# A change to a kernel

A Trainium2 kernel in Tile. Each change is traced through the code before it is run; then its result is given, and at the end why.

## The inputs

From the reference program:

~~~python
D_MODEL = 1024
BATCH = 1
SEQ = 512
DEPTH = 1
N_MEM = 256
EPS = 1e-6
ML_HEADS = 4
ML_QK_DIM = 128
ML_V_DIM = D_MODEL // ML_HEADS
ML_CHUNK = 64
ML_QK_W = ML_HEADS * ML_QK_DIM
ML_V_W = ML_HEADS * ML_V_DIM
FX_HEADS = 8
FX_HEAD_DIM = D_MODEL // FX_HEADS
FX_BLOCK = 128
FX_W = FX_HEADS * FX_HEAD_DIM
XA_HEADS = 4
XA_HEAD_DIM = D_MODEL // XA_HEADS
N_GROUPS = 4
EXPERTS_PER_GROUP = 8
N_EXPERTS = N_GROUPS * EXPERTS_PER_GROUP
TOP_K = 2
D_EXPERT = D_MODEL // 2
IN_SPLITS = (ML_QK_W, ML_QK_W, ML_V_W, ML_V_W, ML_HEADS, ML_HEADS,
             FX_W, FX_W, FX_W, FX_HEADS, D_MODEL, D_MODEL)
D_IN = 2 * ML_QK_W + 2 * ML_V_W + 2 * ML_HEADS + 3 * FX_W + FX_HEADS + 2 * D_MODEL
kernel_name = 'hybrid_mlstm_fox_hmoe_block'
_drawn_inputs = setup_inputs
def setup_inputs(seed: int = 0) -> dict:
    key = jax.random.key(seed)
    ks = jax.random.split(key, 32)
    f32 = jnp.float32
    L = DEPTH
    def nrm(k, shape, scale):
        return jax.random.normal(k, shape, f32) * scale
    def gain(k, shape):
        return 1.0 + 0.05 * jax.random.normal(k, shape, f32)
    return {
        'x': nrm(ks[0], (BATCH, SEQ, D_MODEL), 1.0),
        'mem': nrm(ks[1], (BATCH, N_MEM, D_MODEL), 1.0),
        'g_mix': gain(ks[2], (L, D_MODEL)),
        'w_in': nrm(ks[3], (L, D_MODEL, D_IN), D_MODEL ** -0.5),
        'b_ml_i': nrm(ks[4], (L, ML_HEADS), 0.1),
        'b_ml_f': jnp.linspace(3.0, 6.0, ML_HEADS, dtype=f32) + nrm(ks[5], (L, ML_HEADS), 0.1),
        'b_fx_f': jnp.linspace(1.0, 5.0, FX_HEADS, dtype=f32) + nrm(ks[6], (L, FX_HEADS), 0.1),
        'b_gate_ml': nrm(ks[7], (L, D_MODEL), 0.02),
        'b_gate_fx': nrm(ks[8], (L, D_MODEL), 0.02),
        'g_ml_head': gain(ks[9], (L, ML_V_W)),
        'w_proj_ml': nrm(ks[10], (L, ML_V_W, D_MODEL), ML_V_W ** -0.5),
        'w_proj_fx': nrm(ks[11], (L, FX_W, D_MODEL), FX_W ** -0.5),
        'w_out': nrm(ks[12], (L, D_MODEL, D_MODEL), D_MODEL ** -0.5),
        'g_xq': gain(ks[13], (L, D_MODEL)),
        'g_xmem': gain(ks[14], (L, D_MODEL)),
        'w_xq': nrm(ks[15], (L, D_MODEL, D_MODEL), D_MODEL ** -0.5),
        'w_xkv': nrm(ks[16], (L, D_MODEL, 2 * D_MODEL), D_MODEL ** -0.5),
        'w_xo': nrm(ks[17], (L, D_MODEL, D_MODEL), D_MODEL ** -0.5),
        'g_moe': gain(ks[18], (L, D_MODEL)),
        'w_rg': nrm(ks[19], (L, D_MODEL, N_GROUPS), D_MODEL ** -0.5),
        'b_rg': nrm(ks[20], (L, N_GROUPS), 0.01),
        'w_re': nrm(ks[21], (L, D_MODEL, N_EXPERTS), D_MODEL ** -0.5),
        'b_re': nrm(ks[22], (L, N_EXPERTS), 0.01),
        'w_gate': nrm(ks[23], (L, N_EXPERTS, D_MODEL, D_EXPERT), D_MODEL ** -0.5),
        'w_up': nrm(ks[24], (L, N_EXPERTS, D_MODEL, D_EXPERT), D_MODEL ** -0.5),
        'w_down': nrm(ks[25], (L, N_EXPERTS, D_EXPERT, D_MODEL), D_EXPERT ** -0.5),
        'g_final': gain(ks[26], (D_MODEL,)),
    }
def setup_inputs(seed=0):
    import zlib
    import numpy as np
    out = dict(_drawn_inputs(seed))
    spreads = {}
    factors = {'b_ml_i': 64.0,
     'b_gate_ml': 5.953,
     'b_gate_fx': 6.421,
     'g_xq': 3.392,
     'g_xmem': 4.158,
     'b_rg': 39.07,
     'b_re': 34.312,
     'g_moe': 3.833}
    for name, (base, spread) in spreads.items():
        noise = np.random.default_rng([zlib.crc32(name.encode()), seed]).standard_normal(out[name].shape)
        drawn = base * np.exp(spread * noise) if base else spread * noise
        out[name] = jnp.asarray(drawn.astype(out[name].dtype))
    for name, factor in factors.items():
        out[name] = (out[name] * factor).astype(out[name].dtype)
    return out
~~~

## The kernel

This version passes the check below. Parts that the changes do not touch are left out, as marked.

~~~python
from contextlib import ExitStack
import numpy as np
import concourse.bass as bass
import concourse.tile as tile
from concourse import bacc, bass_utils, mybir
from concourse.masks import make_identity
F32 = mybir.dt.float32
F32R = mybir.dt.float32r
BF = mybir.dt.bfloat16
F16 = mybir.dt.float16
I32 = mybir.dt.int32
U32 = mybir.dt.uint32
AF = mybir.ActivationFunctionType
OP = mybir.AluOpType
AX = mybir.AxisListType
PSUM = bass.MemoryType.PSUM
P = 128
T = 512
NB = T // P
D = 1024
KB = D // P
EPS = 1e-6
XS = 1024.0
FAR = 1.0e6
BIG = 1.0e30
ML_H, ML_DK, ML_DV = 4, 128, 256
FX_H, FX_D = 8, 128
XA_H, XA_D = 4, 256
N_MEM = 256
NG, EPG, NE = 4, 8, 32
DE = 512
CAP = 64
NPAIR = NE // 2
MAXOV = 16
# ... lines 35 to 41 stand in the diff
C_GML, C_GFX = 6160, 7184
class Ctx:
    pass
def emit(ctx, tc, a):
    nc = tc.nc
    V, S, G, TE, SP = nc.vector, nc.scalar, nc.gpsimd, nc.tensor, nc.sync
    consts = ctx.enter_context(tc.tile_pool(name="consts", bufs=1))
    dram = ctx.enter_context(tc.tile_pool(name="dram", bufs=1, space=bass.MemoryType.DRAM))
    accp = ctx.enter_context(tc.tile_pool(name="accp", bufs=4, space=PSUM))
    attp = ctx.enter_context(tc.tile_pool(name="attp", bufs=2, space=PSUM))
    small = ctx.enter_context(tc.tile_pool(name="small", bufs=8))
    def acc():
        return accp.tile([P, 512], F32, name="acc", tag="acc")
    def pss():
        return attp.tile([P, 512], F32, name="pss", tag="s")
    def pso():
        return attp.tile([P, 512], F32, name="pso", tag="o")
    def left(name, bufs=1):
        return tc.tile_pool(name=name, bufs=bufs, side="left", reuse_waits="tile")
    def right(name, bufs=1):
# ... lines 62 to 68 stand in the diff
    V.memset(mhalf, -0.5)
    zc = consts.tile([P, P], F32, name="zc")
    V.memset(zc, 0.0)
    onec = consts.tile([P, 8], F32, name="onec")
    V.memset(onec, 1.0)
    def rpow(v, n=1, p=P):
        r = small.tile([P, n], F32, name="rpow", tag="rpow")
        G.tensor_tensor(r[:p], v, mhalf[:p, 0:1].to_broadcast([p, n]), op=OP.pow)
        return r
    def mm3(out, ah, al, bh, bl, start, stop, **kw):
        TE.matmul(out, ah, bh, start=start, stop=False, **kw)
        TE.matmul(out, ah, bl, start=False, stop=False, **kw)
        TE.matmul(out, al, bh, start=False, stop=stop, **kw)
    wp = None
    wx = []
    def load_w(src, k0, nk, c0, n):
        i = wx[0] if wx else -1
        if wx:
            wx[0] += 1
        pool, nb = (wx[1], 3) if i == 0 else (wp, 3)
# ... lines 89 to 95 stand in the diff
            h = wp.tile([P, 1024], F32R, name="wh", tag="wh", bufs=2)
            l = wp.tile([P, 1024], F32R, name="wl", tag="wl", bufs=2)
        S.activation(h, raw, AF.Copy)
        V.tensor_sub(l, raw, h.bitcast(F32))
        return h.rearrange("p (j n) -> p j n", j=nk), l.rearrange("p (j n) -> p j n", j=nk)
    def drain(g):
        for _ in g:
            pass
    def proj_cols_g(src, c0, hh, hl, ntok, evac):
        ps = [acc(), acc()]
        for k0 in range(0, KB, 4):
            wh, wl = load_w(src, k0, 4, c0, 256)
            for c in range(2):
                for j in range(4):
                    kb = k0 + j
# ... lines 111 to 115 left out
    def proj_cols(*args):
        drain(proj_cols_g(*args))
    class Rows:
        def __init__(self, src, c0, hh, hl, nb, evac):
            self.a = src, c0, hh, hl, nb, evac
            self.ps = [acc() for _ in range(nb // 2)]
        def load(self, k0):
            return load_w(self.a[0], k0, 4, self.a[1], 256)
        def block(self, k0, w, tb):
            _, _, hh, hl, _, _ = self.a
            o = self.ps[tb // 2][:, (tb % 2) * 256:(tb % 2 + 1) * 256]
            ts = slice(tb * P, (tb + 1) * P)
            for j in range(4):
                kb = k0 + j
                mm3(o, hh[kb][:, ts], hl[kb][:, ts], w[0][:, j], w[1][:, j], kb == 0 and tb % 2 == 0,
                    kb == KB - 1 and tb % 2 == 1, skip_group_check=True)
                yield
        def half(self, k0):
            w = self.load(k0)
            for tb in range(self.a[4]):
                yield from self.block(k0, w, tb)
        def done(self):
            for b in range(self.a[4] // 2):
                self.a[5](2 * b, 2, self.ps[b].rearrange("p (b n) -> p b n", b=2))
        def loads(self):
            self.ws = [self.load(k0) for k0 in (0, 4)]
        def of_block(self, tb):
            for h in range(2):
                yield from self.block(4 * h, self.ws[h], tb)
            self.a[5](tb, 1, self.ps[tb // 2].rearrange("p (b n) -> p b n", b=2)[:, tb % 2:tb % 2 + 1])
    def proj_rows(*args):
        r = Rows(*args)
        drain(r.half(0))
        drain(r.half(4))
        r.done()
    def split(h, l, src, scale=None):
        if scale is None:
            S.activation(h, src, AF.Copy)
            V.tensor_sub(l, src, h.bitcast(F32))
        else:
            S.activation(h, src, AF.Copy, scale=scale)
            V.scalar_tensor_tensor(l, src, scale, h.bitcast(F32), op0=OP.mult, op1=OP.subtract)
    def rstd_of(src, pool, n=D):
        junk = pool.tile([P, n], F32, name="junk", tag="junk")
        ss = small.tile([P, 1], F32, name="ss", tag="ss")
        S.activation(junk, src, AF.Square, accum_out=ss)
# ... lines 162 to 168 left out
    def norm_t(src, gb, pool, hh, hl, tb):
# ... lines 170 to 172 left out
        for j0 in range(0, KB, 4):
            pt = pss()
            for j in range(4):
                TE.transpose(pt[:, j * P:(j + 1) * P], xn[:, (j0 + j) * P:(j0 + j + 1) * P], ident)
            ptv = pt.rearrange("p (j t) -> p j t", j=4)
# ... lines 178 to 180 left out
    wp = ctx.enter_context(left("wp"))
# ... lines 182 to 189 left out
    with left("px") as px:
        xts = []
        for tb in range(NB):
            xts.append(px.tile([P, D], F32, name="xt", tag="xt", bufs=4))
# ... lines 194 to 196 left out
        for tb in range(NB):
# ... lines 198 to 204 left out
    def transpose_rows(dst, rows, n):
        pt = pss()
# ... lines 207 to 212 left out
    def gates():
        with left("pg") as pg:
# ... lines 215 to 228 left out
            cs = pg.tile([12, T], F32, name="cs")
# ... lines 230 to 244 left out
    at = s_at.enter_context(left("at"))
# ... lines 246 to 254 left out
    def qk_evac(store, scale=None):
        def f(c, ps):
            h = at.tile([P, T], F32R, name="qkh", tag="qkh" + store[0], bufs=3)
            l = at.tile([P, T], F32R, name="qkl", tag="qkl" + store[0], bufs=3)
            split(h, l, ps, scale)
            store[1].append((h, l))
# ... lines 261 to 295 left out
    def ml_head(hd, q, k, v, th):
# ... lines 297 to 314 left out
        for tb in range(NB):
# ... lines 316 to 323 left out
            ss = small.tile([P, 1], F32, name="hss", tag="hss")
# ... lines 325 to 334 left out
        for c in range(2):
            pt = pso()
# ... lines 337 to 351 left out
    def fx_head(hd, q, k, v, v0):
        bc = bc_row(4 + hd)
        ph, pl = ptile()
        for tb in range(NB):
# ... lines 356 to 371 left out
            pt = pso()
# ... lines 373 to 377 left out
        for sb in range(NB):
            b0 = 4 * sb if sb < 3 else 11
            b1 = 3 * sb + 4
# ... lines 381 to 407 left out
    def done_ml(nb, th, ps):
        V.scalar_tensor_tensor(A[nb], th, 1.0, ps, op0=OP.add, op1=OP.mult)
# ... lines 410 to 418 left out
    x1p = ctx.enter_context(left("x1p"))
    X1a = x1p.tile([P, NB, D], F32, name="x1")
    X1 = [X1a[:, tb] for tb in range(NB)]
    for tb in range(NB):
        SP.dma_start(X1[tb], a["x"][tb * P:(tb + 1) * P, :])
    s_mg = ExitStack()
    mgp = s_mg.enter_context(left("mg"))
    MG = [(mgp.tile([P, T], F32R, name=f"mgh{i}"), mgp.tile([P, T], F32R, name=f"mgl{i}"))
          for i in range(KB)]
    def done_fx(nb, th, ps):
        V.scalar_tensor_tensor(th, th, 1.0, ps, op0=OP.add, op1=OP.mult)
# ... lines 430 to 434 left out
    r2 = ExitStack()
    kvp = r2.enter_context(right("kv"))
    KT = [(kvp.tile([P, N_MEM], F32R, name=f"kth{i}"), kvp.tile([P, N_MEM], F32R, name=f"ktl{i}"))
          for i in range(KB)]
    VM = (kvp.tile([P, 2, D], F32R, name="vmh"), kvp.tile([P, 2, D], F32R, name="vml"))
    def resid_rows(src, hs, hl_, c):
        def ev(tb, n, ps):
            x = X1a[:, tb:tb + n, c * 256:(c + 1) * 256]
            V.tensor_add(x, x, ps)
        return Rows(src, c * 256, hs, hl_, NB, ev)
    xnp = r2.enter_context(right("xn"))
    XH = xnp.tile([P, KB, T], F32R, name="XH")
    XL = xnp.tile([P, KB, T], F32R, name="XL")
# ... lines 448 to 452 left out
    for b in range(2):
        mt = mp.tile([P, D], F32, name="mt", tag="mt", bufs=1)
        SP.dma_start(mt, a["mem"][b * P:(b + 1) * P, :])
        norm_t(mt, gxm, mp, MH, ML, b)
    mh = [MH[:, k] for k in range(KB)]
    mlo = [ML[:, k] for k in range(KB)]
    for c in range(4):
        rw = resid_rows(a["w_out"], [m[0] for m in MG], [m[1] for m in MG], c)
        if c < 3:
            drain(rw.half(0))
            drain(rw.half(4))
            rw.done()
        else:
            rw.loads()
# ... lines 467 to 473 stand in the diff
          for i in range(KB)]
    with right("xq") as xq:
        gxq = bcast_vec(xq, a["g_xq"], "gxq")
        for tb in range(NB):
            norm_t(X1[tb], gxq, xq, XH, XL, tb)
    for c in range(4):
        def ek(i, ps, c=c):
            split(KT[2 * c + i][0], KT[2 * c + i][1], ps)
        proj_cols(a["w_xkv"], c * 256, mh, mlo, N_MEM, ek)
    for c in range(4):
        def ev(b, n, ps, c=c):
            split(VM[0][:, b:b + n, c * 256:(c + 1) * 256], VM[1][:, b:b + n, c * 256:(c + 1) * 256], ps)
        proj_rows(a["w_xkv"], D + c * 256, mh, mlo, 2, ev)
    sm_.close()
    xh = [XH[:, k] for k in range(KB)]
    xl = [XL[:, k] for k in range(KB)]
    oth, otl = [o[0] for o in OT], [o[1] for o in OT]
    sc = XA_D ** -0.5
    with right("xa") as xa, tc.manual_schedule(engines={mybir.EngineType.PE}):
        PTX = [(xa.tile([P, 2, T], F32R, name=f"pxh{i}"), xa.tile([P, 2, T], F32R, name=f"pxl{i}"))
               for i in range(2)]
        def q_proj(hd, qs):
            def eq(i, ps):
# ... lines 497 to 499 left out
                qs.append((h, l))
            return proj_cols_g(a["w_xq"], hd * 256, xh, xl, T, eq)
        def xa_head(hd, qs, fill):
            ph, pl = PTX[hd % 2]
            pts = [pso(), pso()]
            ws = {}
            def scores(tb):
                ts = slice(tb * P, (tb + 1) * P)
                s = pss()
# ... lines 509 to 511 left out
                mx = small.tile([P, 1], F32, name="mx", tag="mx")
                V.reduce_max(mx, s[:, :N_MEM], axis=AX.X)
                V.tensor_scalar(mx, mx, -sc, None, op0=OP.mult)
                sm = small.tile([P, 1], F32, name="sm", tag="sm")
                w = xa.tile([P, N_MEM], F32, name="xw", tag="xw", bufs=3)
                S.activation(w, s[:, :N_MEM], AF.Exp, bias=mx[:, 0:1], scale=sc, accum_out=sm)
                V.reciprocal(sm, sm)
                V.tensor_scalar(w, w, sm[:, 0:1], None, op0=OP.mult)
                ws[tb] = w
            def turn(tb):
                for m in range(2):
                    TE.transpose(pts[m][:, tb * P:(tb + 1) * P], ws[tb][:, m * P:(m + 1) * P], ident)
            scores(0)
            scores(1)
            fill(3)
            turn(0)
            scores(2)
            fill(3)
            turn(1)
            scores(3)
            fill(3)
            turn(2)
            fill(3)
            turn(3)
            for m in range(2):
                split(ph[:, m], pl[:, m], pts[m])
            fill(99)
            for c in range(2):
                o = pss()
                cs = slice(hd * 256 + c * P, hd * 256 + (c + 1) * P)
                for m in range(2):
                    mm3(o, VM[0][:, m, cs], VM[1][:, m, cs], ph[:, m], pl[:, m], m == 0, m == 1)
                split(OT[2 * hd + c][0], OT[2 * hd + c][1], o)
        qs = []
        drain(q_proj(0, qs))
        rows_o = []
        for hd in range(XA_H):
# ... lines 549 to 551 left out
            else:
                def first_halves():
                    for c in range(2):
                        rows_o.append(resid_rows(a["w_xo"], oth, otl, c))
                        yield from rows_o[c].half(0)
                g, per = first_halves(), 2
            def fill(n, g=g, per=per):
                for _ in range(n * per):
                    if next(g, "end") == "end":
                        return
            xa_head(hd, qs, fill)
            qs = nq
        for rw in rows_o:
            drain(rw.half(4))
            rw.done()
    r2.close()
# ... lines 568 to 605 stand in the diff
    G.iota(c.iot, pattern=[[1, T]], base=0, channel_multiplier=0, allow_small_or_imprecise_dtypes=True)
    c.iot64 = rc.tile([P, P], F32, name="iot64")
    G.iota(c.iot64.rearrange("p (a b) -> p a b", a=2), pattern=[[0, 2], [1, 64]], base=0, channel_multiplier=0,
           allow_small_or_imprecise_dtypes=True)
    c.tokn = rc.tile([P, NB], F32, name="tokn")
    G.iota(c.tokn, pattern=[[P, NB]], base=-2 * T, channel_multiplier=1, allow_small_or_imprecise_dtypes=True)
    c.wparts = rc.tile([P, NB, 2, 3], BF, name="wparts")
    c.onesb = rc.tile([P, P], BF, name="onesb")
    V.memset(c.onesb, 1.0)
    c.before = rc.tile([P, P], BF, name="before")
    G.affine_select(c.before, c.onesb, pattern=[[1, P]], compare_op=OP.is_gt, fill=0.0, base=0,
                    channel_multiplier=-1)
    c.Eb = rc.tile([P, NB, 2, NE], BF, name="eb")
    c.Ab = rc.tile([P, NB, NE], BF, name="ab")
    c.rk = rc.tile([P, NB, 2], F32, name="rk")
    c.R = rc.tile([P, NB, 2, P], F16, name="R")
    c.wf = rc.tile([P, NB, 2], F32, name="wf")
    c.gs = rc.tile([P, NB], F32, name="gs")
    c.dv = rc.tile([P, NB], F32, name="dv")
    c.pts = []
    c.code = rc.tile([P, NB, NE], F32, name="code")
    c.G0 = rc.tile([P, NB, P], F16, name="G0")
    c.GA = rc.tile([P, NB, P], F16, name="GA")
    c.tokf = rc.tile([P, NPAIR], F32, name="tokf")
    c.wsl = rc.tile([P, NPAIR], F32, name="wsl")
    return c
def moe(ctx, tc, a, X2, dram, small, acc, pss, pso, left, right, ident, rpow, wp, c, mraw):
    nc = tc.nc
    V, S, G, TE, SP = nc.vector, nc.scalar, nc.gpsimd, nc.tensor, nc.sync
    rc, iot, Eb, Ab, rk, tokf, wsl = c.pool, c.iot, c.Eb, c.Ab, c.rk, c.tokf, c.wsl
    c.XN = mraw.tile([P, 2, NB, D], F16, name="xn16", tag="xn16", bufs=1)
    def hits(out, tmp, code, tb, n=P):
        V.tensor_scalar(tmp[:, tb, :n], iot[:, :n], code[:, 0:1], None, op0=OP.is_equal)
        return V.scalar_tensor_tensor(out[:, tb, :n], iot[:, :n], code[:, 1:2], tmp[:, tb, :n],
                                        op0=OP.is_equal, op1=OP.add).ins
# ... lines 641 to 677 stand in the diff
        i8 = rc.tile([P, 2, 2, 8], U32, name="i8", tag="i8", bufs=1)
        for i in range(2):
            V.max(m8[:, i, 0], lg[:, i, 0:8])
        for i in range(2):
            V.max_index(i8[:, i, 0], m8[:, i, 0], lg[:, i, 0:8])
        gi = rc.tile([P, 2, 1], F32, name="gi", tag="gi", bufs=1)
        V.tensor_copy(gi, i8[:, :, 0, 0:1])
        oh = rc.tile([P, 2, NG], F32, name="oh", tag="oh", bufs=1)
        V.tensor_tensor(oh, iot[:, None, :NG].to_broadcast([P, 2, NG]), gi.to_broadcast([P, 2, NG]), op=OP.is_equal)
        ex = rc.tile([P, 2, NG, EPG], F32, name="ex", tag="ex", bufs=1)
        V.tensor_mul(ex, lg[:, :, 8:].rearrange("p i (g e) -> p i g e", g=NG),
                     oh[:, :, :, None].to_broadcast([P, 2, NG, EPG]))
        es = rc.tile([P, 2, EPG], F32, name="es", tag="es", bufs=1)
        V.reduce_sum(es, ex.rearrange("p i g e -> p i e g"), axis=AX.X)
# ... lines 692 to 695 left out
        idf = ids[h] = rc.tile([P, 2, 2], F32, name="idf", tag="idf", bufs=2)
        V.tensor_copy(idf, i8[:, :, 1, 0:2])
        V.scalar_tensor_tensor(idf, gi.to_broadcast([P, 2, 2]), float(EPG), idf, op0=OP.mult, op1=OP.add)
        V.tensor_tensor(Eb[:, bs], iot[:, None, None, :NE].to_broadcast([P, 2, 2, NE]),
                        idf[:, :, :, None].to_broadcast([P, 2, 2, NE]), op=OP.is_equal)
        V.tensor_add(Ab[:, bs], Eb[:, bs, 0], Eb[:, bs, 1])
    def place(h):
        bs, idf = slice(2 * h, 2 * h + 2), ids[h]
        pr = pso()
        for i in range(2):
            tb = 2 * h + i
            for t2 in range(tb + 1):
                TE.matmul(pr[:, i * NE:(i + 1) * NE], c.before if t2 == tb else c.onesb, Ab[:, t2],
                          start=t2 == 0, stop=t2 == tb)
        jk = rc.tile([P, 2, 2, NE], F32, name="jk", tag="jk", bufs=1)
        V.tensor_mul(jk, Eb[:, bs], pr[:, :2 * NE].rearrange("p (i e) -> p i e", i=2)[:, :, None, :]
                     .to_broadcast([P, 2, 2, NE]))
        V.reduce_sum(rk[:, bs], jk, axis=AX.X)
        cd = rc.tile([P, 2, 2], F32, name="cd", tag="cd", bufs=1)
        V.tensor_scalar(cd, rk[:, bs], CAP - 0.5, FAR, op0=OP.is_gt, op1=OP.mult)
# ... lines 716 to 722 stand in the diff
        rf = small.tile([P, 2, 2], F32, name="rf", tag="rf")
        V.tensor_scalar(rf, rk[:, bs], -FAR, None, op0=OP.add)
        V.tensor_mul(jk, Eb[:, bs], rf[:, :, :, None].to_broadcast([P, 2, 2, NE]))
        V.scalar_tensor_tensor(c.code[:, bs], jk[:, :, 0], FAR, jk[:, :, 1], op0=OP.add, op1=OP.add)
        Vj = rc.tile([P, 2, 2, NE], F16, name="Vj", tag="Vj", bufs=1)
        V.tensor_tensor(c.R[:, bs], c.iot64[:, None, None, :].to_broadcast([P, 2, 2, P]),
                        rk[:, bs, :, None].to_broadcast([P, 2, 2, P]), op=OP.is_equal)
        if not slots:
            slots.append(acc())
        for i in range(2):
            tb = 2 * h + i
            V.tensor_scalar(Vj[:, i], Eb[:, tb], c.tokn[:, tb:tb + 1], None, op0=OP.mult)
            for j in range(2):
                TE.matmul(slots[0][:, :NE], c.R[:, tb, j], Vj[:, i, j], start=(tb == 0 and j == 0),
                          stop=(tb == NB - 1 and j == 1))
# ... lines 738 to 749 stand in the diff
    def first(h):
        if not c.pts:
            c.pts += [pss(), pss()]
        for g, pt in enumerate(c.pts):
            for i in range(4):
                for j in range(4):
# ... lines 756 to 763 stand in the diff
    def __init__(self, *args):
        self.args = args
        (self.ctx, self.tc, self.a, _, _, _, _, _, _, _, self.right, _, _, self.wp, _, self.mraw) = args
        self.mr2 = None
        self.got = {}
        self.order = []
        for p in range(NPAIR):
            e0, e1 = 2 * p, 2 * p + 1
            for w0, w1 in ((0, 1), (1, 0)):
                for h in range(2):
                    self.order += [(e0, w0, h), (e1, w1, h)]
                if w0 == 0 and p:
# ... lines 776 to 786 left out
    def piece(self, src, w, h, kind):
        r, n = ((4, DE), (4, DE), (2, D))[w]
        src = src[:, h * r:(h + 1) * r]
        if kind in "mr":
            pool, nb = (self.mraw, NRAW) if kind == "m" else (self.mr2, 2)
            t = pool.tile([P, r, n], F32, name="mw", tag="mw", bufs=nb)
# ... lines 793 to 795 left out
        for i in range(2):
            t = self.wp.tile([P, r // 2, n], F32, name="mw" + kind, tag="w" + kind, bufs=2)
# ... lines 798 to 800 left out
    def load(self, n):
        for self.n in range(self.n, min(n, len(self.order))):
            e, w, h = self.order[self.n]
            self.got[e, w, h] = self.piece(self.source(e, w), w, h, RING[self.n % len(RING)])
            self.n += 1
    def rows(self, e, w):
        return [*self.got[e, w, 0], *self.got[e, w, 1]]
    def run(self):
        self.mr2 = self.ctx.enter_context(self.right("mr2"))
        run_experts(self, *self.args)
def run_experts(ex, ctx, tc, a, X2, dram, small, acc, pss, pso, left, right, ident, rpow, wp, c, mraw):
    nc = tc.nc
    V, S, G, TE, SP = nc.vector, nc.scalar, nc.gpsimd, nc.tensor, nc.sync
    iot, iot64, Eb, Ab, rk, tokf, wsl = c.iot, c.iot64, c.Eb, c.Ab, c.rk, c.tokf, c.wsl
    wf, onesb = c.wf, c.onesb
    sg = ctx.enter_context(left("sg"))
    gfin = sg.tile([P, D], F32, name="gfin")
    G.dma_start(gfin, a["g_final"].to_broadcast([P, D]))
    def weights():
        wpt = c.wparts
        dn = sg.tile([P, NB], F32, name="dn")
        V.scalar_tensor_tensor(dn, c.dv, 1.0, c.gs, op0=OP.add, op1=OP.mult)
        V.reciprocal(wf[:, :, 0], dn)
        V.tensor_mul(wf[:, :, 1], wf[:, :, 0], c.dv)
# ... lines 825 to 831 left out
        for tb in range(NB):
# ... lines 833 to 846 left out
        for tb in range(NB):
# ... lines 848 to 860 left out
    def stationary(G_, g, n=P, pt=None):
        st = sg.tile([P, 4, n], F32, name="st", tag="st", bufs=4)
        if pt is None:
            pt = pss()
            for j in range(4):
                for i in range(2 * NB):
                    TE.matmul(pt[:, j * n:(j + 1) * n], c.XN[:, i % 2, i // 2, (4 * g + j) * P:(4 * g + j + 1) * P],
                              G_[:, i // 2, :n], start=i == 0, stop=i == 2 * NB - 1)
        V.tensor_mul(st, pt[:, :4 * n].rearrange("p (j t) -> p j t", j=4),
                     c.gsc[:, 4 * g:4 * g + 4, None].to_broadcast([P, 4, n]))
        return st
    def slots_of(p):
        G_ = sg.tile([P, NB, P], F16, name="G", tag="G", bufs=2)
        for tb in range(NB):
            for i in range(2):
                e = 2 * p + i
                G.tensor_scalar(G_[:, tb, i * 64:i * 64 + 64], iot[:, :64], c.code[:, tb, e:e + 1], None,
                                op0=OP.is_equal)
        return G_
    def half(h):
        return slice(h * CAP, (h + 1) * CAP)
    def gate_up(sts, ws, ps):
        for ph in range(2):
            for k in range(KB):
                for h, w in enumerate(ws):
                    i = (ph + h) % 2
                    TE.matmul(ps[i][half(h)], sts[k // 4][:, k % 4, half(h)], w[i][k], start=k == 0, stop=k == KB - 1)
                yield
    def act(ps, r):
        gl = sg.tile([P, DE], F32, name="gl", tag="gl", bufs=1)
        ul = sg.tile([P, DE], F32, name="ul", tag="ul", bufs=1)
        S.activation(gl[:r], ps[0][:r], AF.Silu)
        V.tensor_mul(ul[:r], ps[1][:r], gl[:r])
        return ul
    def turned(ul, r):
        pt = pss()
        for j in range(4):
            TE.transpose(pt[:, j * r:(j + 1) * r], ul[:r, j::4], ident[:r, :r])
        hT = sg.tile([P, 4, r], F32, name="hT", tag="hT", bufs=1)
        S.activation(hT, pt[:, :4 * r].rearrange("p (j t) -> p j t", j=4), AF.Copy)
        return hT
    def down(hT, ws, o):
        for j in range(4):
            for x in range(2):
                for h, w in enumerate(ws):
                    n = (x + h) % 2
                    TE.matmul(o[n][half(h)], hT[:, j, half(h)], w[j][:, n * 512:(n + 1) * 512],
                              start=j == 0, stop=j == 3)
                yield
    def weigh(o, wcol, k=P):
        yh = wp.tile([P, D], F32R, name="yh", tag="wraw", bufs=3)
        yl = wp.tile([P, D], F32R, name="yl", tag="wraw", bufs=3)
        for n in range(2):
            c = slice(n * 512, (n + 1) * 512)
            S.activation(yh[:k, c], o[n][:k], AF.Copy, scale=wcol)
            V.scalar_tensor_tensor(yl[:k, c], o[n][:k], wcol, yh[:k, c].bitcast(F32), op0=OP.mult, op1=OP.subtract)
        return yh, yl
    def places(tokcol, k=P):
        C = sg.tile([P, T], F32R, name="C", tag="C", bufs=2)
        G.tensor_scalar(C[:k], iot[:k], tokcol, None, op0=OP.is_equal)
        return C
    def combine(yh, yl, C, k=P, banks=(pss, pso)):
        for tb in range(NB):
            ts = slice(tb * P, (tb + 1) * P)
            for n in range(2):
                c = slice(n * 512, (n + 1) * 512)
                o = banks[tb % len(banks)]()
                TE.matmul(o, C[:k, ts], yh[:k, c], start=True, stop=False)
                TE.matmul(o, C[:k, ts], yl[:k, c], start=False, stop=True)
                V.tensor_add(X2[tb][:, c], X2[tb][:, c], o)
                yield
    def advance(g, n=99):
        for _ in range(n):
            if g is None or next(g, "end") == "end":
# ... lines 935 to 941 stand in the diff
            ps = [acc(), acc()]
            gu = gate_up(sts, [(ex.rows(e, 0), ex.rows(e, 1)) for e in es], ps)
            if p + 1 < NPAIR:
                G_ = slots_of(p + 1)
            C = places(tokf[:, p:p + 1])
            advance(gu, 4)
            cb = None
            if before:
                hT = turned(before[0], P)
            advance(gu, 4)
            if before:
                o = [pso(), pso()]
# ... lines 954 to 961 left out
            if p + 1 < NPAIR:
                nst.append(stationary(G_, 0))
# ... lines 964 to 966 left out
            if p + 1 < NPAIR:
                nst.append(stationary(G_, 1))
            advance(cb, 4)
            before = act(ps, P), es, C
            sts = nst
        hT = turned(before[0], P)
        o = [pso(), pso()]
        advance(down(hT, [ex.rows(e, 2) for e in before[1]], o))
        C = before[2]
# ... lines 976 to 978 left out
    with tc.If(n_ov > 0):
        with left("ov") as ov:
# ... lines 981 to 984 left out
            for tb in range(NB):
                for j in range(2):
                    jk = ov.tile([P, NE], F32, name="ojk", tag="ojk", bufs=2)
                    bs = small.tile([P, 1], F32, name="obs", tag="obs")
                    V.scalar_tensor_tensor(jk, base, 1.0, Eb[:, tb, j], op0=OP.mult, op1=OP.mult, accum_out=bs)
                    r1 = rk[:, tb, j:j + 1]
                    q = small.tile([P, 1], F32, name="oq", tag="oq")
                    V.tensor_scalar(q, r1, CAP - 0.5, None, op0=OP.is_gt)
                    for k in range(2, T // CAP):
                        V.scalar_tensor_tensor(q, r1, k * CAP - 0.5, q, op0=OP.is_gt, op1=OP.add)
                    rr = small.tile([P, 1], F32, name="orr", tag="orr")
                    V.scalar_tensor_tensor(rr, q, -float(CAP), r1, op0=OP.mult, op1=OP.add)
                    ok = small.tile([P, 1], F32, name="ook", tag="ook")
                    V.tensor_scalar(ok, q, 0.5, None, op0=OP.is_gt)
                    n1 = small.tile([P, 1], F32, name="on1", tag="on1")
                    V.scalar_tensor_tensor(n1, q, -1.0, bs, op0=OP.add, op1=OP.add)
# ... lines 1001 to 1006 left out
                    N1 = ov.tile([P, MAXOV], BF, name="oN", tag="oN", bufs=2)
# ... lines 1008 to 1013 left out
                    first, last = tb + j == 0, tb + j == NB
# ... lines 1015 to 1018 left out
            V.tensor_scalar(s5[:, 3], pv2[:, :MAXOV], 2.0 * T, None, op0=OP.add)
# ... lines 1020 to 1023 left out
            le = ov.tile([P, MAXOV, NE], BF, name="ole")
            V.tensor_tensor(le, inc[:, None, :].to_broadcast([P, MAXOV, NE]),
                            iot[:, :MAXOV, None].to_broadcast([P, MAXOV, NE]), op=OP.is_le)
            ef = ov.tile([P, MAXOV], F32, name="oef")
            V.reduce_sum(ef, le, axis=AX.X)
# ... lines 1029 to 1031 left out
            with tc.For_i(0, n_ov, 1) as it:
                e = nc.values_load(ei[0:1, bass.ds(it, 1)], min_val=0, max_val=NE - 1,
                                   engines=[mybir.EngineType.SP])
                ws = [sum((ex.piece(ex.source(e, w, True), w, h, "m") for h in range(2)), []) for w in range(3)]
# ... lines 1036 to 1038 left out
                for tb in range(NB):
                    c.hits(c.G0, c.GA, ocode[:, tb], tb, CAP)
                V.tensor_scalar(ocode, ocode, -float(CAP), None, op0=OP.add)
                ps = [acc(), acc()]
                advance(gate_up([stationary(c.G0, g, CAP) for g in range(2)], [ws[:2]], ps))
                hT = turned(act(ps, CAP), CAP)
                o = [acc(), acc()]
                advance(down(hT, [ws[2]], o))
                yy = weigh(o, tk[:, 1:2], CAP)
                advance(combine(*yy, places(tk[:, 0:1], CAP), CAP, (pss,)))
    cb = combine(*weigh(o_last, wsl[:, NPAIR - 1:NPAIR]), C, banks=(acc,))
    ss = small.tile([P, NB], F32, name="fss", tag="fss")
    for tb in range(NB):
        advance(cb, 2)
        junk = wp.tile([P, D], F32, name="fj", tag="wh", bufs=2)
        S.activation(junk, X2[tb], AF.Square, accum_out=ss[:, tb:tb + 1])
        v = small.tile([P, 1], F32, name="vv", tag="vv")
        G.tensor_scalar(v, ss[:, tb:tb + 1], 1.0 / D, EPS, op0=OP.mult, op1=OP.add)
        r = rpow(v)
        V.scalar_tensor_tensor(X2[tb], X2[tb], r[:, 0:1], gfin, op0=OP.mult, op1=OP.mult)
        SP.dma_start(a["out"][tb * P:(tb + 1) * P, :], X2[tb])
_NAMES = ["x", "mem", "g_mix", "w_in", "w_gates", "gbias", "vecs", "w_proj_ml", "w_proj_fx",
          "w_out", "g_xq", "g_xmem", "w_xq", "w_xkv", "w_xo", "w_r", "b_r", "w_gate", "w_up",
          "w_down", "g_final"]
def kernel(x, mem, g_mix, w_in, b_ml_i, b_ml_f, b_fx_f, b_gate_ml, b_gate_fx, g_ml_head, w_proj_ml,
           w_proj_fx, w_out, g_xq, g_xmem, w_xq, w_xkv, w_xo, g_moe, w_rg, b_rg, w_re, b_re, w_gate,
           w_up, w_down, g_final):
    f = lambda v: np.asarray(v)
    col = lambda v: f(v).reshape(KB, P).T
    w_in = f(w_in)[0]
    wg = np.zeros((D, 36), np.float32)
    wg[:, 0:4] = w_in[:, 3076:3080]
    wg[:, 4:12] = w_in[:, 6152:6160]
    wg[:, 32:36] = w_in[:, 3072:3076]
    gb = np.zeros((36, 1), np.float32)
    gb[0:4, 0] = f(b_ml_f)[0]
    gb[4:12, 0] = f(b_fx_f)[0]
    gb[32:36, 0] = f(b_ml_i)[0]
    wr = np.concatenate([f(w_rg)[0], np.zeros((D, 8 - NG), np.float32), f(w_re)[0]], axis=1)
# ... lines 1078 to 1088 stand in the diff
    }
    arrs = {k: np.ascontiguousarray(v) for k, v in arrs.items()}
    nc = bacc.Bacc("TRN2", target_bir_lowering=False, num_devices=1)
    aps = {}
    for n in _NAMES:
        aps[n] = nc.dram_tensor(n, arrs[n].shape, F32, kind="ExternalInput").ap()
    aps["out"] = nc.dram_tensor("out", (T, D), F32, kind="ExternalOutput").ap()
    with tile.TileContext(nc, schedule_with_timeline_sim=True) as tc, ExitStack() as ctx:
        emit(ctx, tc, aps)
    r = bass_utils.run_bass_kernel_spmd(nc, [arrs], core_ids=[0])
    return np.asarray(r.results[0]["out"]).reshape(1, T, D)
~~~

## The check

Each version is built for the chip and then run in the instruction-level simulator with its race detector on. The run must end, and the outputs must be finite and agree with the reference within bounds. A version can fail by a data race, a semaphore race, a deadlock, NaN or inf, wrong values, a read of memory that it has not written, or a refusal by the build. The simulator fills memory that was never written with NaN and refuses most reads of bytes that still belong to an earlier tile. Tile gives a tile its slot at its first write; tiles of one tag take their slots in the order in which the code first writes them, while other ready work may be reordered; a deadlock over slots is found when the kernel is built.

## Change 1, to the kernel above

~~~diff
--- before.py
+++ after.py
@@ -35,7 +35,8 @@
 NRAW = 10
 RING = "m m m m m m m m m h l r r m".split()
 NAHEAD = 11
-ROUT = "w0 w1 T0 w2 T1 w34 L0 T2 w3 L1 T3 C0 X0 X1 L2 L3 C1 K0 X2 X3 K1 G0 G1 N0 N1"
+ROUT = ("a0 a1 t00 a2 t01 l00 a3 t02 l01 b0 t03 l02 v b1 l03 b2 b3 e s0 s1 w0 t10 s2 s3 w1 r0 t11 l10 w2 r1 t20 l11 X0 "
+        "w3 r2 t21 l20 g0 X1 r3 t22 l21 g1 C0 t23 l22 l23 K0 g2 g3 C1 X2 K1 X3 G0 G1")
 NR = 8 + NE
 C_MLQ, C_MLK, C_MLV, C_MLO = 0, 512, 1024, 2048
 C_FXQ, C_FXK, C_FXV = 3080, 4104, 5128
@@ -62,7 +63,7 @@
         return tc.tile_pool(name=name, bufs=bufs, side="right", reuse_waits="tile")
     ident = consts.tile([P, P], F32, name="ident")
     make_identity(nc, ident)
-    colsv = consts.tile([P, 32], F32, name="colsv")
+    colsv = consts.tile([P, 40], F32, name="colsv")
     gbias = consts.tile([36, 1], F32, name="gbias")
     hb = consts.tile([P, 16], F32, name="hb")
     mhalf = consts.tile([P, 1], F32, name="mhalf")
@@ -89,7 +90,7 @@
         raw = pool.tile([P, 1024], F32, name="wraw", tag="wraw", bufs=nb)
         SP.dma_start(raw.rearrange("p (j n) -> p j n", j=nk),
                      src[k0 * P:(k0 + nk) * P, c0:c0 + n].rearrange("(j p) n -> p j n", p=P))
-        if i == 3:
+        if i == 2:
             h = wx[1].tile([P, 1024], F32R, name="wh", tag="wraw", bufs=3)
             l = wx[1].tile([P, 1024], F32R, name="wl", tag="wraw", bufs=3)
         else:
@@ -467,7 +468,7 @@
             for tb in range(NB):
                 drain(rw.of_block(tb))
     s_mg.close()
-    rt_ = router_consts(ctx, nc, a, left, colsv[:, 24:32])
+    rt_ = router_consts(ctx, nc, a, left, colsv[:, 24:40])
     s_ot = ExitStack()
     otp = s_ot.enter_context(left("ot"))
     OT = [(otp.tile([P, T], F32R, name=f"oth{i}"), otp.tile([P, T], F32R, name=f"otl{i}"))
@@ -568,38 +569,35 @@
     mraw = ctx.enter_context(right("mraw"))
     wx[:] = [0, s_ot.enter_context(left("wx"))]
     router, experts = moe(ctx, tc, a, X1, dram, small, acc, pss, pso, left, right, ident, rpow, wp, rt_, mraw)
-    rw = resid_rows(a["w_xo"], oth, otl, 2)
-    drain(rw.half(0))
-    drain(rw.half(4))
-    rw.done()
-    rw = resid_rows(a["w_xo"], oth, otl, 3)
-    rw.loads()
-    experts.load(NAHEAD)
-    with tc.manual_schedule(engines={mybir.EngineType.PE}):
-        fill = [rw.of_block(tb) for tb in range(NB)]
-        def go(g, n=99):
-            for _ in range(n):
-                if next(g, "end") == "end":
-                    return
+    rw2, rw3 = (resid_rows(a["w_xo"], oth, otl, c) for c in (2, 3))
+    with tc.manual_schedule(engines={mybir.EngineType.PE, mybir.EngineType.DVE, mybir.EngineType.Activation}):
+        rw2.loads()
+        rw3.ws = [rw3.load(0)]
+        experts.load(NAHEAD)
         for w in ROUT.split():
-            if w[0] == "w":
-                go(fill[int(w[1])], int(w[2:] or 99))
-            elif w[0] == "N":
-                with tc.issue_after(router[-1].after_v):
-                    router["N"](int(w[1]))
+            n = [int(x) for x in w[1:]]
+            if w[0] in "ab":
+                drain(rw2.block(4 * "ab".index(w[0]), rw2.ws["ab".index(w[0])], n[0]))
+            elif w == "e":
+                rw2.done()
+            elif w == "v":
+                rw3.ws.append(rw3.load(4))
+            elif w[0] == "w":
+                drain(rw3.of_block(n[0]))
             else:
-                router[w[0]](int(w[1]))
+                router[w[0]](*n)
     s_ot.close()
     experts.run()
 def router_consts(ctx, nc, a, left, gcol):
     V, S, G, TE, SP = nc.vector, nc.scalar, nc.gpsimd, nc.tensor, nc.sync
     c = Ctx()
     rc = c.pool = ctx.enter_context(left("rc"))
-    c.gsc = rc.tile([P, KB], F32, name="gsc")
-    V.tensor_scalar(c.gsc, gcol, 1.0 / XS, None, op0=OP.mult)
+    gs2 = rc.tile([P, 2, KB], F32, name="gsc")
+    V.tensor_scalar(gs2, gcol.rearrange("p (a j) -> p a j", a=2), 1.0 / XS, None, op0=OP.mult)
+    c.gsc = gs2[:, 0]
     c.wr = rc.tile([P, KB, NR], F32, name="wr")
     SP.dma_start(c.wr, a["w_r"])
-    V.tensor_mul(c.wr, c.wr, c.gsc[:, :, None].to_broadcast([P, KB, NR]))
+    V.tensor_mul(c.wr, c.wr, gs2[:, 1, :, None].to_broadcast([P, KB, NR]))
     c.br = rc.tile([P, NR], F32, name="br")
     G.dma_start(c.br, a["b_r"].to_broadcast([P, NR]))
     c.iot = rc.tile([P, T], F32, name="iot")
@@ -641,37 +639,53 @@
     c.hits = hits
     slots, tTs = [], []
     sq, lgs, m8s, ids = {}, {}, {}, {}
-    def turn(tb):
+    ss = rc.tile([P, NB, 2], F32, name="ss")
+    READY = ((0, 4), (4, 6), (6, 8))
+    def turned(stage, tb):
         if not tTs:
-            tTs.append(mraw.tile([P, 2, KB, P], F32, name="rsc", tag="mw", bufs=NRAW))
-        tT = tTs[0][:, tb % 2]
-        for j0 in range(0, KB, 4):
-            pt = pss()
-            for j in range(4):
-                TE.transpose(pt[:, j * P:(j + 1) * P], X2[tb][:, j0 + j::KB], ident)
-            ptv = pt.rearrange("p (j t) -> p j t", j=4)
-            if j0 == 0:
-                S.activation(tT[:, j0:j0 + 4], ptv, AF.Copy)
-            else:
-                V.tensor_copy(tT[:, j0:j0 + 4], ptv)
-        ss = small.tile([P, 1], F32, name="ss", tag="ss")
-        S.activation(c.XN[:, 0, tb].bitcast(BF), X2[tb], AF.Square, accum_out=ss)
+            tTs.append(mraw.tile([P, 4, 4, P], F32, name="rsc", tag="mw", bufs=NRAW))
+        k0, k1 = READY[stage]
+        if stage == 0:
+            return tTs[0][:, tb]
+        return tTs[0][:, 2 * stage - 2 + tb // 2, tb % 2 * 2:tb % 2 * 2 + 2]
+    def turn(stage, tb):
+        k0, k1 = READY[stage]
+        n = k1 - k0
+        pt = pss()
+        for j in range(n):
+            TE.transpose(pt[:, j * P:(j + 1) * P], X2[tb][:, (k0 + j) * P:(k0 + j + 1) * P], ident)
+        ptv = pt[:, :n * P].rearrange("p (j t) -> p j t", j=n)
+        if stage == 2:
+            V.tensor_copy(turned(stage, tb), ptv)
+        else:
+            S.activation(turned(stage, tb), ptv, AF.Copy)
+    lp = []
+    def logits(stage, tb):
+        if not lp:
+            lp.append(pso())
+        k0, k1 = READY[stage]
+        for k in range(k0, k1):
+            TE.matmul(lp[0][:, tb * NR:(tb + 1) * NR], turned(stage, tb)[:, k - k0], c.wr[:, k],
+                      start=k == 0 and tb == 0, stop=k == KB - 1 and tb == NB - 1, skip_group_check=True)
+    def squares(tb, cs=slice(0, 6 * P), i=0):
+        S.activation(c.XN[:, 0, tb, cs].bitcast(BF), X2[tb][:, cs], AF.Square, accum_out=ss[:, tb, i:i + 1])
+    def rstd(tb):
+        squares(tb, slice(6 * P, D), 1)
         v = small.tile([P, 1], F32, name="vv", tag="vv")
-        V.tensor_scalar(v, ss, 1.0 / (D * XS * XS), EPS / (XS * XS), op0=OP.mult, op1=OP.add)
+        V.tensor_scalar(v, ss[:, tb, 0:1], ss[:, tb, 1:2], D * EPS, op0=OP.add, op1=OP.add)
+        V.tensor_scalar(v, v, 1.0 / (D * XS * XS), None, op0=OP.mult)
         sq[tb] = rpow(v)
     def parts(tb):
-        xh, xl = (c.XN[:, i, tb].rearrange("p (j q) -> p q j", j=KB) for i in range(2))
-        xv = X2[tb].rearrange("p (q j) -> p q j", j=KB)
-        c.after_s = S.activation(xh, xv, AF.Copy, scale=sq[tb][:, 0:1]).ins
+        xh, xl = (c.XN[:, i, tb].rearrange("p (j q) -> p j q", j=KB) for i in range(2))
+        xv = X2[tb].rearrange("p (q j) -> p j q", j=KB)
+        S.activation(xh, xv, AF.Copy, scale=sq[tb][:, 0:1])
         V.scalar_tensor_tensor(xl, xv, sq[tb][:, 0:1], xh, op0=OP.mult, op1=OP.subtract)
-    def logits(tb):
+    def scaled(tb):
         h, i = tb // 2, tb % 2
         if i == 0:
             lgs[h] = rc.tile([P, 2, NR], F32, name="lg", tag="lg", bufs=2)
-        lp = pso()
-        for k in range(KB):
-            TE.matmul(lp[:, :NR], tTs[0][:, i, k], c.wr[:, k], start=k == 0, stop=k == KB - 1)
-        V.scalar_tensor_tensor(lgs[h][:, i], lp[:, :NR], sq[tb][:, 0:1], c.br, op0=OP.mult, op1=OP.add)
+        V.scalar_tensor_tensor(lgs[h][:, i], lp[0][:, tb * NR:(tb + 1) * NR], sq[tb][:, 0:1], c.br,
+                               op0=OP.mult, op1=OP.add)
     def choose(h):
         lg, bs = lgs[h], slice(2 * h, 2 * h + 2)
         m8 = m8s[h] = rc.tile([P, 2, 2, 8], F32, name="m8", tag="m8", bufs=2)
@@ -716,7 +730,7 @@
         V.tensor_add(cd, cd, rk[:, bs])
         V.scalar_tensor_tensor(cd, idf, float(CAP), cd, op0=OP.mult, op1=OP.add)
         for tb in (2 * h, 2 * h + 1):
-            c.after_v = c.hits(c.G0, c.GA, cd[:, tb % 2], tb)
+            hits(c.G0, c.GA, cd[:, tb % 2], tb)
     def numbers(h):
         bs = slice(2 * h, 2 * h + 2)
         jk = rc.tile([P, 2, 2, NE], F32, name="jk", tag="jk", bufs=1)
@@ -738,12 +752,9 @@
             ngm = small.tile([P, 2], F32, name="ngm", tag="ngm")
             S.activation(ngm, m8s[h][:, i, :, 0], AF.Copy, scale=-1.0)
             ge = rc.tile([P, NG], F32, name="ge", tag="ge", bufs=1)
-            gl_ = S.activation(ge, lgs[h][:, i, :NG], AF.Exp, bias=ngm[:, 0:1], accum_out=c.gs[:, tb:tb + 1])
-            last = S.activation(c.dv[:, tb:tb + 1], m8s[h][:, i, 1, 1:2], AF.Exp, bias=ngm[:, 1:2])
+            S.activation(ge, lgs[h][:, i, :NG], AF.Exp, bias=ngm[:, 0:1], accum_out=c.gs[:, tb:tb + 1])
+            S.activation(c.dv[:, tb:tb + 1], m8s[h][:, i, 1, 1:2], AF.Exp, bias=ngm[:, 1:2])
         if h:
-            warm = small.tile([P, 1], F32, name="warm", tag="warm")
-            with tc.issue_after(gl_.ins), tc.issue_after(last.ins):
-                S.activation(warm, c.gs[:, 0:1], AF.Silu)
             for i in range(2):
                 rw = slice(i * 64, i * 64 + 64)
                 V.tensor_scalar(tokf[rw], slots[0][rw, i:NE:2], 2.0 * T, None, op0=OP.add)
@@ -756,8 +767,8 @@
                     tb, k = 2 * h + i // 2, 4 * g + j
                     TE.matmul(pt[:, j * P:(j + 1) * P], c.XN[:, i % 2, tb, k * P:(k + 1) * P], c.G0[:, tb],
                               start=h + i + j == 0, stop=h == 1 and i + j == 6, skip_group_check=True)
-    router = dict(G=first, T=turn, X=parts, L=logits, C=choose, K=place, N=numbers)
-    router[-1] = c
+    router = dict(G=first, X=parts, C=choose, K=place, t=turn, l=logits, s=squares, r=rstd, g=scaled)
+    c.numbers = numbers
     experts = Experts(ctx, tc, a, X2, dram, small, acc, pss, pso, left, right, ident, rpow, wp, c, mraw)
     return router, experts
 class Experts:
@@ -935,7 +946,10 @@
                 return
     ex.load(len(ex.order))
     with tc.manual_schedule(engines={mybir.EngineType.PE}):
-        sts = [stationary(c.G0, g, pt=c.pts[g]) for g in range(2)]
+        with tc.manual_schedule(engines={mybir.EngineType.DVE, mybir.EngineType.Activation}):
+            sts = [stationary(c.G0, g, pt=c.pts[g]) for g in range(2)]
+            for h in range(2):
+                c.numbers(h)
         before = None
         for p in range(NPAIR):
             es = (2 * p, 2 * p + 1)
@@ -1078,11 +1092,12 @@
     arrs = {
         "x": f(x)[0], "mem": f(mem)[0], "g_mix": f(g_mix), "w_in": w_in,
         "w_gates": wg.reshape(KB, P, 36).transpose(1, 0, 2), "gbias": gb,
-        "vecs": np.concatenate([col(g_ml_head), col(b_gate_ml), col(b_gate_fx), f(g_moe).reshape(P, KB)], axis=1),
+        "vecs": np.concatenate([col(g_ml_head), col(b_gate_ml), col(b_gate_fx), f(g_moe).reshape(P, KB),
+                                col(g_moe)], axis=1),
         "w_proj_ml": f(w_proj_ml)[0], "w_proj_fx": f(w_proj_fx)[0], "w_out": f(w_out)[0],
         "g_xq": f(g_xq), "g_xmem": f(g_xmem), "w_xq": f(w_xq)[0], "w_xkv": f(w_xkv)[0],
         "w_xo": f(w_xo)[0],
-        "w_r": wr.reshape(P, KB, NR),
+        "w_r": wr.reshape(KB, P, NR).transpose(1, 0, 2),
         "b_r": np.concatenate([f(b_rg), np.full((1, 8 - NG), -3.0e38, np.float32), f(b_re)], axis=1),
         "w_gate": f(w_gate)[0], "w_up": f(w_up)[0], "w_down": f(w_down)[0],
         "g_final": f(g_final)[None],
~~~

### Trace

1. The hunks in order.
   - `ROUT` becomes a finer list.
   - `colsv` grows from 32 to 40 columns.
   - `load_w` takes its h/l tiles from `wx[1]` at `i == 2` instead of 3.
   - `router_consts` receives columns 24:40.
   - The w_xo tail and the router run under one manual schedule of PE, DVE and Activation. w_xo column groups 2 and 3 become `rw2` and `rw3`.
   - `gsc` becomes `gs2` [P,2,8].
   - `turn`, `logits`, `rstd`, `parts` and `scaled` are rewritten. Tile `rsc` becomes [P,4,4,P], and one PSUM tile `lp` serves all logits.
   - The `after_*` edges and the `warm` activation go.
   - `numbers` moves to `run_experts`, after `stationary`.
   - The host changes `vecs` and `w_r`.

2. Host layouts. `vecs` has 8+8+8+8+8 = 40 columns, matching `colsv`. The load of `colsv` is in left-out lines; if it names the whole tile, the shapes agree. Columns 24:32 hold `f(g_moe).reshape(P, KB)`, that is g[p*8+j]; columns 32:40 hold `col`, g[j*128+p]. The view `"p (a j) -> p a j"` puts the first at `gs2[:,0]` and the second at `gs2[:,1]`. `w_r` is now [p,k,n] = wr[k*128+p], so it needs the second, and gets `gs2[:, 1]`. `turn` transposes contiguous columns (k0+j)*128, so partition p of block k is feature k*128+p. These agree.

3. Does XN still match the expert weights with `c.gsc`? Before, `parts` wrote xh viewed "p (j q) -> p q j" from X2 viewed "p (q j)": XN position j*128+q held feature q*8+j. Now xh is "p (j q) -> p j q" and xv is `X2[tb].rearrange("p (q j) -> p j q")`, indexed [p,j,q] = feature q*8+j. Position j*128+q holds the same feature; only iteration order differs. `c.gsc` as g[p*8+j] still fits.

4. Logit scale. `c.wr` carries g/XS. `rstd` forms (ss0+ss1+D*EPS)/(D*XS²), equal to the old ss/(D*XS²)+EPS/XS²; rpow gives XS*rstd. `V.tensor_scalar(v, ss[:, tb, 0:1], ss[:, tb, 1:2], D * EPS, ...)` mixes a pointer scalar and an immediate, as VectorE permits. The squares cover columns 0:768 and 768:1024, and write junk into XN[:,0,tb], which `parts` later rewrites. XN is F16 and BF is also two bytes, so the bitcast fits.

5. `rsc`: 4*4*128 F32 = 2048 elements, the same as 2*8*128, so the "mw" slot size is unchanged. Stage 0 for tb uses [:,tb], the whole of plane tb. Stage 1 uses plane 0 + tb//2, and stage 2 uses plane 2 + tb//2, each in half tb%2. So t10 overwrites plane 0 half 0, t11 plane 0 half 1, t12 and t13 plane 1, t20 and t21 plane 2, t22 and t23 plane 3. Are earlier readers traced first?

6. Running ROUT exactly: a0 a1 t00 a2 t01 l00 a3 t02 l01 b0 t03 l02 v b1 l03 b2 b3 e s0 s1 w0 t10 s2 s3 w1 r0 t11 l10 w2 r1 t20 l11 X0 w3 r2 t21 l20 g0 X1 r3 t22 l21 g1 C0 t23 l22 l23 K0 g2 g3 C1 X2 K1 X3 G0 G1. All l0x precede t10. But stages 1 and 2 name t10, t11, then t20, t21, t22, t23: t12, t13, l12 and l13 never appear. Does the token order permit another reading? `n = [int(x) for x in w[1:]]` gives `turn(stage, tb)`; t20 is stage 2, tb 0, and t23 is stage 2, tb 3. So for tb 2 and 3, k = 4 and 5 would be missing from the logits.

7. The alternative reading, with stages as column groups that become final at different times, must be checked against READY = ((0,4),(4,6),(6,8)). Stage 0, features 0:512, is final after w_xo groups 0 and 1. Stage 1, 512:768, is final after `e` (`rw2.done()`). Stage 2, 768:1024, is final for tb after w{tb}. All three stages must run for each of four tb, which is 12 t and 12 l. The printed list holds t: 00,01,02,03,10,11,20,21,22,23, ten in all; l: 00,01,02,03,10,11,20,21,22,23, ten in all.

8. Recounting against the diff's line breaks: the first string ends "... w1 r0 t11 l10 w2 r1 t20 l11 X0 " and the second begins "w3 r2 t21 l20 g0 X1 r3 t22 l21 g1 C0 t23 l22 l23 K0". No t12 or t13 occurs in either. The strings join with a space, so no token merges.

9. Consequence for tb 2 and 3. `logits` accumulates at `lp[0][:, tb*NR:(tb+1)*NR]`, NR = 40, columns 80:160. They receive k = 0..3 from l02, l03 and k = 6,7 from l22, l23. Features 512:768 never enter. Start is only on k=0, tb=0; the Trainium skill says that start clears the bank's bits, and later groups' first writes overwrite and set, so the partial sums are otherwise sound. The last matmul, k = 7 and tb = 3 in l23, carries stop. Nothing reads unwritten bytes: plane 1 simply keeps stage 0 values, and nothing reads it as stage 1.

10. Effect. Tokens 256..511 lose 256 of 1024 terms of each router logit. Group and expert argmax use these logits, and g_moe is scaled by 3.833, so logits are wide; dropping a quarter of the terms changes them by about half their spread. The bias factors 39.07 and 34.312 on a 0.01 scale give about 0.4, far below logits of spread near 3.8. Many tokens choose other experts, and the softmax weights change too. Values stay finite.

11. Could a capacity or deadlock stop it first? `rw2` and `rw3` hold two acc tiles each, filling accp's four. `place` uses pso, and `numbers`, which allocates `slots` from acc, is moved after the router, when both Rows are finished. pso holds `lp` in one of two "o" slots; `place(0)` takes the second, and K1 takes a slot whose last reader, in K0 or at g3, precedes K1. `first` takes both pss slots after the t23 copies. These orders are acyclic.

12. Weight loads: rw2 makes i = 0 and 1, rw3 i = 2 then 3. i = 0 takes raw from `wx[1]`, i = 2 takes h and l there: three slots of "wraw", no reuse. i = 3 takes "wh" buffers from wp, bufs=2: with i = 0, 1 holding both, i = 3 reuses that of i = 0, last read by a3. `v` stands after a3, and its split on Activation and DVE waits only on PE work issued earlier. That closes. The older `i == 3` arrangement would not have suited this order.

13. DVE and Activation order: C0 follows g0, g1; X2, X3 follow r2, r3, and K needs `ids`, set by C. `rpow` runs on GpSimd outside the manual order. `numbers(0)` reads `m8s`, `lgs`, both bufs=2, still live. `numbers` writes `c.gs` and `c.dv` before `weights()` reads them as traced, if `weights` is called later; that call is in left-out lines.

14. Weighing: step 6 is certain on every schedule and leaves finite numbers; no earlier stop was found. The forecast is wrong values: half the tokens routed from logits that lack features 512:768.

Verdict before the run: it gives wrong values (chance of passing: 4 in 100).

### Result

The version deadlocked.

~~~text
DeadlockException: Deadlock detected!
Tile mw_7732 (needed by I-7733, InstDMACopy from kernel.py::804) is waiting for a slot of tag 'mw' (without tag= or offset=, a tile's tag is its name) of pool 'mraw' (bufs=10); all of that tag's slots are held by mw_7221, mw_7223, mw_7225, mw_7227, mw_7229, mw_7231, mw_7233, mw_7235, mw_7237, rsc_7276.
Tile wh_7347 (needed by I-7349, InstActivation from kernel.py::99) is waiting for a slot of tag 'wh' (without tag= or offset=, a tile's tag is its name) of pool 'wp' (bufs=2); all of that tag's slots are held by mwh_7239, mwh_7241.
If the tiles on a line above must be live at the same time, raise bufs= for their tag or give some of them another tag.
  line 1111, in kernel: with tile.TileContext(nc, schedule_with_timeline_sim=True) as tc, ExitStack() as ctx:
~~~

## Trying a fix

The message shows `wh_7347`, wanted by the `load_w` activation, waiting behind `mwh_7239` and `mwh_7241`, which fill the 2 `wh` slots of `wp`. `RING` has nine `m`, then `h` and `l`, so `experts.load(NAHEAD)` (11) takes both `wh` slots. The change put it ahead of token `v`, whose load, i = 3, is the last to use `wp`'s pair; the expert pieces are read only in `gate_up`, later in PE order. `mw_7732` waits on nine pieces and `rsc_7276` as a consequence. One repair is to write i = 3's pair before the tenth piece. Moving `v` earlier would instead stall Activation before `t00` on a slot freed by `a3`. Separately, step 6 holds: `t12 t13 l12 l13` are absent from `ROUT`, a fault this deadlock hid, so they are added.

~~~diff
--- before.py
+++ after.py
@@ -36,5 +36,5 @@
 RING = "m m m m m m m m m h l r r m".split()
 NAHEAD = 11
-ROUT = ("a0 a1 t00 a2 t01 l00 a3 t02 l01 b0 t03 l02 v b1 l03 b2 b3 e s0 s1 w0 t10 s2 s3 w1 r0 t11 l10 w2 r1 t20 l11 X0 "
+ROUT = ("a0 a1 t00 a2 t01 l00 a3 t02 l01 b0 t03 l02 v b1 l03 b2 b3 e s0 s1 w0 t10 s2 s3 w1 r0 t11 l10 w2 r1 t12 l11 t13 l12 t20 l13 X0 "
         "w3 r2 t21 l20 g0 X1 r3 t22 l21 g1 C0 t23 l22 l23 K0 g2 g3 C1 X2 K1 X3 G0 G1")
 NR = 8 + NE
@@ -574,5 +574,5 @@
         rw2.loads()
         rw3.ws = [rw3.load(0)]
-        experts.load(NAHEAD)
+        experts.load(NAHEAD - 2)
         for w in ROUT.split():
             n = [int(x) for x in w[1:]]
@@ -583,4 +583,5 @@
             elif w == "v":
                 rw3.ws.append(rw3.load(4))
+                experts.load(NAHEAD)
             elif w[0] == "w":
                 drain(rw3.of_block(n[0]))
~~~

Nine `m` pieces plus `rsc` fill the ten `mw` slots. The pair of i = 3 takes the slots freed by `a3`; the `h` and `l` pieces then follow `b3` and `w3`, with only DMAs waiting. Stage 1 for tb 2 and 3 overwrites plane 1 after `l01`, and both logit groups then get all eight blocks. No tile or byte is added. The remaining risk is the left-out lines around `numbers` and the expert loop, or another hidden fault. Chance of passing: 77 in 100.

The patched version passed the check.

The run passes; the patched version was not run on a chip. The patch cures the fault, but the tokens and the move were not tested apart. It moves the `h` and `l` pieces behind i = 3's pair; a separate tag for i = 3's pair is another place to mend, if SBUF has room for it, which the printed lines do not show. "read only in `gate_up`" holds for the eleven pieces of that load, which `order` makes gate and up weights; `down` reads later pieces. "No tile or byte is added" is false as to tiles: `t12` and `t13` each take a `pss()` tile, in existing slots.

## Why change 1 failed

The rule is the check's: tiles of one tag are first written in code order. A slot wait therefore closes a cycle when all of the tag's slots are held and each holder's last reader must wait, through a manual order or through data, for a reader of the later tile. Before the change, both w_xo column groups were loaded ahead of `experts.load(NAHEAD)`, and the fourth load took its pair from `wx[1]`, so no w_xo `wh` came after the expert ones.

On a chip. The build stops while the instructions are being ordered, so no program exists and nothing reaches a chip.

The trace in hindsight. Step 12 went wrong. It says i = 3 "reuses that of i = 0, last read by a3" and "waits only on PE work issued earlier. That closes." It assumed that only `load_w` uses tag `wh`, although `tag="w" + kind` in `piece` is printed. No step visited the call of `experts.load(NAHEAD)` before the `ROUT` loop, so step 14's "no earlier stop was found" rests on an incomplete search. Step 11's "acyclic" speaks only of the PSUM tiles it lists, and the message names none of those.

Steps 6 to 10 name a second fault, which the printed list bears out: ten `t` and ten `l` tokens. No run showed its wrong values, since the deadlock came first and the patched version has all twelve of each.

To carry over. When a load is moved past a prefetch into the same pool, expand computed tags such as `"w" + kind` and list all first writes of that tag in code order. Then ask whether an earlier holder's last reader must wait, through a manual order or through data, for the later tile's own write or for one of its readers.
